# A change to a kernel

A Trainium2 kernel in raw Bass. Each change is traced through the code before it is run; then its result is given, and at the end why.

## The inputs

From the reference program:

~~~python
D_MODEL = 1024
BATCH = 1
SEQ = 1024
DEPTH = 1
HEAD_DIM = 64
FOX_HEADS = 8
FOX_WIDTH = FOX_HEADS * HEAD_DIM
MLSTM_HEADS = 8
MLSTM_QK_DIM = 32
MLSTM_V_DIM = 64
MLSTM_QK_WIDTH = MLSTM_HEADS * MLSTM_QK_DIM
MLSTM_V_WIDTH = MLSTM_HEADS * MLSTM_V_DIM
MIX_WIDTH = FOX_WIDTH + MLSTM_V_WIDTH
CONV_WIDTH = 4
FOX_BLOCK = 128
MLSTM_CHUNK = 64
SPLIT_WIDTHS = (FOX_WIDTH, FOX_WIDTH, FOX_WIDTH, FOX_HEADS,
                MLSTM_QK_WIDTH, MLSTM_QK_WIDTH, MLSTM_V_WIDTH,
                MLSTM_HEADS, MLSTM_HEADS, MLSTM_V_WIDTH)
IN_PROJ_WIDTH = sum(SPLIT_WIDTHS)
N_EXPERTS = 32
TOP_K = 4
D_EXPERT = D_MODEL
SWIGLU_ALPHA = 1.702
SWIGLU_LIMIT = 7.0
MOE_BLOCK = 128
NORM_EPS = 1e-5
kernel_name = "hymba_fox_mlstm_moe_layer"
_drawn_inputs = setup_inputs
def setup_inputs(seed: int = 0) -> dict:
    key = jax.random.key(seed)
    ks = jax.random.split(key, 20)
    n = jax.random.normal
    L = DEPTH
    return {
        "x": n(ks[0], (BATCH, SEQ, D_MODEL), jnp.float32),
        "attn_norm_w": 1.0 + 0.02 * n(ks[1], (L, D_MODEL), jnp.float32),
        "w_in": n(ks[2], (L, D_MODEL, IN_PROJ_WIDTH), jnp.float32) * D_MODEL ** -0.5,
        "fox_f_bias": 3.0 + 0.5 * n(ks[3], (L, FOX_HEADS), jnp.float32),
        "fox_q_norm_w": 1.0 + 0.02 * n(ks[4], (L, HEAD_DIM), jnp.float32),
        "fox_k_norm_w": 1.0 + 0.02 * n(ks[5], (L, HEAD_DIM), jnp.float32),
        "fox_out_norm_w": 1.0 + 0.02 * n(ks[6], (L, FOX_WIDTH), jnp.float32),
        "mlstm_conv_w": 0.5 * n(ks[7], (L, CONV_WIDTH, 2 * MLSTM_QK_WIDTH), jnp.float32),
        "mlstm_i_bias": 0.1 * n(ks[8], (L, MLSTM_HEADS), jnp.float32),
        "mlstm_f_bias": 3.0 + 0.5 * n(ks[9], (L, MLSTM_HEADS), jnp.float32),
        "mlstm_out_norm_w": 1.0 + 0.02 * n(ks[10], (L, MLSTM_V_WIDTH), jnp.float32),
        "w_out": n(ks[11], (L, MIX_WIDTH, D_MODEL), jnp.float32) * MIX_WIDTH ** -0.5,
        "moe_norm_w": 1.0 + 0.02 * n(ks[12], (L, D_MODEL), jnp.float32),
        "router_w": n(ks[13], (L, D_MODEL, N_EXPERTS), jnp.float32) * D_MODEL ** -0.5,
        "router_b": 0.01 * n(ks[14], (L, N_EXPERTS), jnp.float32),
        "expert_w_gate_up": n(ks[15], (L, N_EXPERTS, D_MODEL, 2 * D_EXPERT), jnp.float32) * D_MODEL ** -0.5,
        "expert_b_gate_up": 0.01 * n(ks[16], (L, N_EXPERTS, 2 * D_EXPERT), jnp.float32),
        "expert_w_down": n(ks[17], (L, N_EXPERTS, D_EXPERT, D_MODEL), jnp.float32) * D_EXPERT ** -0.5,
        "expert_b_down": 0.01 * n(ks[18], (L, N_EXPERTS, D_MODEL), jnp.float32),
    }
def setup_inputs(seed=0):
    import zlib
    import numpy as np
    out = dict(_drawn_inputs(seed))
    spreads = {}
    factors = {'mlstm_i_bias': 8.0, 'expert_b_gate_up': 8.0, 'expert_b_down': 8.0}
    for name, (base, spread) in spreads.items():
        noise = np.random.default_rng([zlib.crc32(name.encode()), seed]).standard_normal(out[name].shape)
        drawn = base * np.exp(spread * noise) if base else spread * noise
        out[name] = __import__('jax').numpy.asarray(drawn.astype(out[name].dtype))
    for name, factor in factors.items():
        out[name] = (out[name] * factor).astype(out[name].dtype)
    return out
~~~

## The kernel

This version passes the check below. Parts that the changes do not touch are left out, as marked.

~~~python
import math
import concourse.bass as bass
from concourse import mybir
P = 128
D = 1024
S = 1024
TT = S // P
KT = D // P
H = 8
HD = 64
QK = 32
AUG = HD + 2
SC = 2 * HD
VA = HD + 1
NE = 32
TOPK = 4
CH = 512
W_IN = 3096
EPS = 1e-5
ALPHA = 1.702
LIMIT = 7.0
NEG = -1e30
UN = 64
NW = 3 * UN
# ... lines 25 to 27 left out
NCH = 6
GU = 4
HC = CH // 2
C_FQ, C_FK, C_FV, C_FF, C_MQ, C_MV, C_MI, C_MF, C_MO = 0, 512, 1024, 1536, 1544, 2056, 2568, 2576, 2584
def layer_kernel(nc, A, out):
# ... lines 33 to 40 left out
    A_E = A_RAW + 48 * KB
# ... lines 42 to 44 left out
        def take(self, name, shape, dt=f32):
            n = 4
            for d in shape[1:]:
                n *= d
            t = nc.alloc_sbuf_tensor_at(name, shape, dt, offset=self.at)
            self.at += (n + 63) // 64 * 64
            assert self.at <= self.end, name
            return t
# ... lines 53 to 59 left out
    left = nc.sbuf_usable_end - A_E
    ext = Region(A_E, left)
    ident = ext.take("ident", [P, P])
    ones = ext.take("ones", [P, P])
    before = ext.take("before", [P, P])
# ... lines 65 to 95 left out
    bank_pairs = [nc.alloc_psum_tensor(f"banks{2 * i}_{2 * i + 1}", [P, 2 * CH], f32) for i in range(4)]
    ps = [bank_pairs[i // 2][:, (i % 2) * CH:(i % 2 + 1) * CH] for i in range(8)]
    def pair(i, n):
        return bank_pairs[i][:, 0:n]
# ... lines 100 to 126 left out
    def mm3(pe, o, lh, ll, rh, rl, start, stop):
        pe.matmul(o, lh, rh, start=start, stop=False)
        pe.matmul(o, lh, rl, start=False, stop=False)
        return pe.matmul(o, ll, rh, start=False, stop=stop)
# ... lines 131 to 153 left out
    def stage1():
        s_x = [sem("s1_x0"), sem("s1_x1")]
# ... lines 156 to 434 left out
    def stage2():
# ... lines 436 to 444 left out
        with nc.Block() as block:
# ... lines 446 to 496 left out
            def _(act):
# ... lines 498 to 500 left out
                def spread(t):
                    if t >= 2:
                        act.wait_ge(s_S, t - 1)
                    for h in range(H):
                        rows = slice(32 * (h % 4), 32 * (h % 4) + 32)
# ... lines 506 to 528 left out
            def _(dve):
# ... lines 530 to 563 left out
                for t in range(TT):
# ... lines 565 to 586 left out
                    for h in range(H):
                        j, g = h % 4, h // 4
                        rows, cols = slice(32 * j, 32 * j + 32), slice(j * VA, (j + 1) * VA)
# ... lines 590 to 692 left out
    def stage3():
# ... lines 694 to 701 left out
        with nc.Block() as block:
# ... lines 703 to 724 left out
            def _(pool):
# ... lines 726 to 742 left out
                def scale(t):
# ... lines 744 to 762 left out
            def _(act):
                act.activation(cneg[0:H], R[0:H], ACT.Copy, scale=-1.0).then_inc(s_cneg, 1)
                def turned(kind, i, g):
# ... lines 766 to 768 left out
                    if kind == "p":
# ... lines 770 to 773 left out
                        act.activation(PTS[:, slot % 4, 0, 0:w], b[:, 0:w * P].rearrange("p (j c) -> p j c", c=P), ACT.Copy).then_inc(s_hi, 1)
                    elif kind == "k":
                        act.activation(KA[:, 4 * g:4 * g + 4, tok(i)], b[:].rearrange("p (h c) -> p h c", h=4), ACT.Copy).then_inc(s_hi, 1)
                    else:
                        act.activation(QA[:, i % 2, 4 * g:4 * g + 4], b[:].rearrange("p (h c) -> p h c", h=4), ACT.Copy).then_inc(s_hi, 1)
                def values_hi(t):
                    act.wait_ge(s_vl[t % 2], 16 * (t // 2 + 1))
                    act.activation(VHL[:, t, :, 0], vraw[:, t % 2].rearrange("p (h d) -> p h d", h=H), ACT.Copy).then_inc(s_vhi, 1)
# ... lines 782 to 807 left out
            def _(dve):
                dve.tensor_copy(QB[HD:HD + 32].rearrange("p a h c -> p (a h c)"), bc(ones[HD:HD + 32, 0:1], [32, 2 * H * P])).then_inc(s_one, 1)
                dve.wait_ge(s_cneg, 1)
                dve.scalar_tensor_tensor(out=cneg2[0:H], in0=R[0:H], scalar=-1.0, in1=cneg[0:H].bitcast(f32), op0=ALU.mult, op1=ALU.subtract).then_inc(s_cneg, 1)
                def turned(kind, i, g):
# ... lines 813 to 815 left out
                    if kind == "p":
                        w = len(blocks_of(i // H, g))
                        at = PTS[:, PT_OF[kind, i, g] % 4]
                        dve.tensor_tensor(at[:, 1, 0:w], b[:, 0:w * P].rearrange("p (j c) -> p j c", c=P), at[:, 0, 0:w].bitcast(f32), ALU.subtract).then_inc(s_lo, 1)
                    elif kind == "k":
                        dve.tensor_tensor(KB_[0:HD, 4 * g:4 * g + 4, tok(i)], b[0:HD].rearrange("p (h c) -> p h c", h=4),
                                          KA[0:HD, 4 * g:4 * g + 4, tok(i)].bitcast(f32), ALU.subtract).then_inc(s_lo, 1)
                    else:
                        at = QA[HD:P, i % 2, 4 * g:4 * g + 4]
                        dve.tensor_tensor(at, b[HD:P].rearrange("p (h c) -> p h c", h=4), at.bitcast(f32), ALU.subtract).then_inc(s_lo, 1)
                def values_lo(t):
                    dve.wait_ge(s_vhi, t + 1)
                    dve.tensor_tensor(VHL[:, t, :, 1], vraw[:, t % 2].rearrange("p (h d) -> p h d", h=H), VHL[:, t, :, 0].bitcast(f32), ALU.subtract).then_inc(s_vlo, 1)
# ... lines 829 to 835 left out
                def outputs(t, g):
                    dve.wait_ge(s_pv, PT_OF["p", t * H + 4 * g + 3, t // 4] + 1)
                    dve.tensor_reduce(MIX[:, t, 4 * g * HD:(4 * g + 4) * HD].rearrange("p (h d) -> p h d", h=4),
                                      ps[6 + g].rearrange("p (h a d) -> p h d a", h=4, a=2), X, ALU.add).then_inc(s_o, 1)
# ... lines 840 to 845 left out
                def squares(t):
# ... lines 847 to 849 left out
                    dve.tensor_reduce(fsum[:, t % 2], osq[:].rearrange("p (h c) -> p h c", h=H), X, ALU.add).then_inc(s_fsum, 1)
# ... lines 851 to 964 left out
    def stage4():
# ... lines 966 to 968 left out
        s_wb, s_rw, s_x, s_st = s4("wb"), s4("rw"), [s4("x0"), s4("x1")], [s4("st0"), s4("st1")]
# ... lines 970 to 972 left out
        with nc.Block() as block:
            @block.sync
            def _(sp):
# ... lines 976 to 981 left out
                for t in range(TT + 1):
                    if t < TT:
                        if t >= 2:
                            sp.wait_ge(s_x1, t - 1)
                        sp.dma_start(xr[:, t % 2], x2[tok(t), :]).then_inc(s_x[t % 2], 16)
                    if t >= 1:
                        sp.wait_ge(s_x1, t)
                        sp.dma_start(dX1[tok(t - 1), :], x1[:, (t - 1) % 2]).then_inc(s_st[(t - 1) % 2], 16)
                        sp.wait_ge(s_h2, t)
                        sp.dma_start(dH2[tok(t - 1), :], h2[:, (t - 1) % 2]).then_inc(s_sh[(t - 1) % 2], 16)
                for i in range(2):
                    sp.wait_ge(s_st[i], 16 * TT // 2)
# ... lines 994 to 1002 left out
            def _(act):
                def mixed_hi(t):
# ... lines 1005 to 1007 left out
                    act.activation(XT[:, t % 2, 0].rearrange("p k c -> p (k c)"), pair(3, D), ACT.Copy).then_inc(s_mhi, 1)
                mixed_hi(0)
                for c in range(2):
                    for q in range(4):
                        act.wait_ge(s_raw[c][q], 16)
                        act.activation(WH[:, c, 2 * q:2 * q + 2], WRAW[:, c, 2 * q:2 * q + 2], ACT.Copy).then_inc(s_hi, 1)
                for t in range(TT + 1):
                    if t + 1 < TT:
                        mixed_hi(t + 1)
                    if t >= 1:
# ... lines 1018 to 1020 left out
                        act.activation(h2T[:].rearrange("p k c -> p (k c)"), pair(2, D), ACT.Copy).then_inc(s_h2T, 1)
# ... lines 1022 to 1027 left out
            def _(dve):
                def mixed_lo(t):
                    dve.wait_ge(s_mhi, t + 1)
                    dve.tensor_tensor(XT[:, t % 2, 1].rearrange("p k c -> p (k c)"), pair(3, D), XT[:, t % 2, 0].bitcast(f32).rearrange("p k c -> p (k c)"), ALU.subtract).then_inc(s_mlo, 1)
                mixed_lo(0)
                for c in range(2):
                    for q in range(4):
                        dve.wait_ge(s_hi, 4 * c + q + 1)
                        ks = slice(2 * q, 2 * q + 2)
                        dve.tensor_tensor(WL[:, c, ks], WRAW[:, c, ks], WH[:, c, ks].bitcast(f32), ALU.subtract).then_inc(s_w, 1)
                dve.wait_ge(s_wb, 16)
                dve.wait_ge(s_rw, 32)
                for t in range(TT):
# ... lines 1041 to 1043 left out
                    dve.wait_ge(s_x[t % 2], 16 * (t // 2 + 1))
                    if t >= 2:
                        dve.wait_ge(s_st[t % 2], 16 * (t // 2))
                        dve.wait_ge(s_ss, t - 1)
                    dve.tensor_tensor(x1[:, t % 2], xr[:, t % 2], pair(t % 2, D), ALU.add).then_inc(s_x1, 1)
# ... lines 1049 to 1054 left out
                    if t >= 1:
                        dve.wait_ge(s_l, t)
                        dve.tensor_tensor(logits[:, t - 1], ps[4][:, 0:NE], rb[:], ALU.add).then_inc(s_lg, 1)
                dve.wait_ge(s_l, TT)
                dve.tensor_tensor(logits[:, TT - 1], ps[4][:, 0:NE], rb[:], ALU.add).then_inc(s_lg, 1)
# ... lines 1060 to 1110 left out
    be = r5.take("be", [P, NE])
# ... lines 1112 to 1128 left out
    def stage5():
# ... lines 1130 to 1134 left out
        with nc.Block() as block:
            @block.sync
            def _(sp):
                sp.wait_ge(s_z, 1)
                sp.dma_start(dTok.rearrange("(s p) a -> s (p a)", p=UN), zrow[0:SBMAX + 2]).then_inc(s_zd, 16)
# ... lines 1140 to 1155 left out
                for i in range(2):
                    sp.dma_start(tokr[0:SBMAX, i * UN:(i + 1) * UN], units[i:i + SBMAX]).then_inc(s_tk, 16)
# ... lines 1158 to 1179 left out
            def _(dve):
# ... lines 1181 to 1184 left out
                dve.tensor_tensor(g4[:], m8[:, :, 0:TOPK], bc(m8[:, :, 0:1], [P, TT, TOPK]), ALU.subtract).then_inc(s_m, 1)
# ... lines 1186 to 1188 left out
                dve.tensor_reduce(selS[:], sel[:].rearrange("p (t k) e -> p t e k", k=TOPK), X, ALU.add).then_inc(s_sel, 1)
# ... lines 1190 to 1197 left out
                for j in range(1, S // UN):
                    link(dve.scalar_tensor_tensor(out=nb[:], in0=cnt, scalar=float(j * UN), in1=nb[:], op0=ALU.is_gt, op1=ALU.add))
                link(dve.tensor_tensor_scan(be[:], onesE[:], nb[:], 0.0, ALU.mult, ALU.add))
                link(dve.tensor_tensor(bs[:], be[:], nb[:], ALU.subtract))
                link(dve.scalar_tensor_tensor(out=rank[:], in0=bc(bs[:].unsqueeze(1), [P, TT, NE]), scalar=float(UN), in1=ps[0][:, 0:TT * NE].rearrange("p (t e) -> p t e", e=NE), op0=ALU.mult, op1=ALU.add))
                link(dve.tensor_tensor(rank[:], rank[:], tsum[:, 0:TT], ALU.add))
# ... lines 1204 to 1206 left out
                link(dve.tensor_reduce(posf[:], prod[:], X, ALU.add))
                dve.tensor_copy(pos[:], posf[:]).then_inc(s_pos, 1)
                link(dve.tensor_scalar(ns[:], nb[:], 0.0, None, ALU.is_gt))
                for j in range(3, S // UN, 3):
                    link(dve.scalar_tensor_tensor(out=ns[:], in0=nb[:], scalar=float(j), in1=ns[:], op0=ALU.is_gt, op1=ALU.add))
                link(dve.tensor_tensor_scan(se[:], onesE[:], ns[:], 0.0, ALU.mult, ALU.add))
                link(dve.tensor_scalar(le[:], se[:], srow[:, 0:1], None, ALU.is_le))
                link(dve.tensor_reduce(entf[:, 0:1], le[:], X, ALU.add))
                link(dve.tensor_scalar(entf[:, 0:1], entf[:, 0:1], float(NE - 1), None, ALU.min))
                link(dve.tensor_scalar(hot[:], iotaE[:], entf[:, 0:1], None, ALU.is_equal))
                link(dve.tensor_tensor(ns[:], ns[:], se[:], ALU.subtract))
                link(dve.scalar_tensor_tensor(out=ns[:], in0=ns[:], scalar=3.0, in1=bs[:], op0=ALU.mult, op1=ALU.add))
                link(dve.scalar_tensor_tensor(out=ns[:], in0=srow[:, 0:1].broadcast_to([P, NE]), scalar=3.0, in1=ns[:], op0=ALU.mult, op1=ALU.add))
                link(dve.tensor_tensor(ns[:], ns[:], hot[:], ALU.mult))
                link(dve.tensor_reduce(entf[:, 1:2], ns[:], X, ALU.add))
                link(dve.tensor_tensor(hot[:], be[:], hot[:], ALU.mult))
                link(dve.tensor_reduce(entf[:, 3:4], hot[:], X, ALU.add))
                link(dve.tensor_tensor(entf[:, 2:3], entf[:, 3:4], entf[:, 1:2], ALU.subtract))
# ... lines 1225 to 1228 left out
                dve.tensor_scalar(diag[:], ident[:, 0:SSB + 1], entf[:, 0:1], None, ALU.mult).then_inc(s_diag, 1)
                link(dve.memset(rowkey[:], -1.0))
                for g in range(4):
                    dve.tensor_scalar(rowkey[32 * g:32 * g + NE, g // 2:g // 2 + 1], srow[32 * g:32 * g + NE], -32.0 * g, None, ALU.add)
                dve.wait_ge(s_braw, 16 * 12)
                up = braw[0:64].rearrange("p (j g n) -> p j g n", j=3, g=2)[:, :, 1]
                dve.tensor_scalar(up, up, 1.0, None, ALU.add).then_inc(s_bt, 1)
                up = braw[64:128, HC:CH]
                dve.tensor_scalar(up, up, 1.0, None, ALU.add).then_inc(s_bt, 1)
                dve.wait_ge(s_bt, 2)
                dve.tensor_copy(btab[:], braw[:]).then_inc(s_bt, 1)
                dve.wait_ge(s_bt, 3)
                for at in (32, 96):
                    rows = slice(at, at + NE)
                    dve.tensor_tensor(btab[rows], braw[rows], btab[rows].bitcast(f32), ALU.subtract)
# ... lines 1244 to 1249 left out
                link(dve.tensor_reduce(gsum[:], g4[:], X, ALU.add))
# ... lines 1251 to 1260 left out
            def _(pe):
# ... lines 1262 to 1268 left out
                for g in range(2):
                    for i in range(2 * GU):
                        c, j = i // 2, i % 2
                        rows, at = slice(64 * (c // 3), 64 * (c // 3) + NE), (c % 3) * CH + g * HC + j * P
                        q, n = c // 3, 6 - 4 * (c // 3)
                        last = pe.transpose(ps[4 + q][:, (g * n + i % 6) * NE:(g * n + i % 6 + 1) * NE], braw[rows, at:at + P], ident[rows, rows])
                last.then_inc(s_bT, 1)
                pe.wait_ge(s_tk, 32)
                pe.transpose(ps[2][:, 0:SBMAX], tokr[0:SBMAX], ident[0:SBMAX, 0:SBMAX]).then_inc(s_tT, 1)
    w_gu = A["expert_w_gate_up"][0].rearrange("e (k p) n -> e p k n", p=P)
    w_dn = A["expert_w_down"][0].rearrange("e (k p) n -> e p k n", p=P)
    b_gu, b_dn = A["expert_b_gate_up"][0], A["expert_b_down"][0]
# ... lines 1281 to 1288 stand in the diff
    r6e = Region(ext.at, nc.sbuf_usable_end - ext.at)
    yb = r6e.take("yb", [P, 2, CH])
    btab = r6e.take("btab", [P, 3 * CH], f32r)
    hot_e = r6e.take("hot_e", [P, 2, P], f32r)
    r6t = Region(A_TR, 4 * KB)
    sg = r6t.take("sg", [P, 2, HC])
    qa = r6t.take("qa", [P, 2, HC])
    xg = r6e.take("xg", [P, 2, D])
# ... lines 1297 to 1301 left out
    HK = KT // 2
    TOP = ALPHA * LIMIT / (1.0 + math.exp(-ALPHA * LIMIT))
    s_raw = [nc.alloc_semaphore(f"s6_raw{i}") for i in range(3)]
    s_hi, s_w = nc.alloc_semaphore("s6_hi"), nc.alloc_semaphore("s6_w")
    def load(sp, c, e):
        for g in range(2):
            if c < GU:
                dst = RAW[:, c % 3, :, g * HC:(g + 1) * HC]
                src = w_gu[bass.ds(e, 1), :, :, g * D + c * HC:g * D + (c + 1) * HC]
            else:
                dst = RAW[:, c % 3, g * HK:(g + 1) * HK]
                src = w_dn[bass.ds(e, 1), :, g * HK:(g + 1) * HK, (c - GU) * CH:(c - GU + 1) * CH]
            sp.dma_start(dst, src.rearrange("a p k n -> p (a k) n")).then_inc(s_raw[c % 3], 16)
    def bias_of(c):
        if c < GU:
            return b_gu.rearrange("e (g n) -> e g n", g=2)[:, :, c * HC:(c + 1) * HC]
        return b_dn[:, (c - GU) * CH:(c - GU + 1) * CH]
    def bias_rows(rows, j, c):
        at = rows[:, j * CH:(j + 1) * CH]
        return at.rearrange("p (g n) -> p g n", g=2) if c < GU else at
    def split_hi(act, i, hf):
        ks = slice(hf * HK, (hf + 1) * HK)
        act.activation(VH[:, i, ks], RAW[:, i, ks], ACT.Copy).then_inc(s_hi, 1)
    def split_lo(dve, i, hf, rounded):
        dve.wait_ge(s_hi, rounded)
        ks = slice(hf * HK, (hf + 1) * HK)
        dve.tensor_tensor(VL[:, i, ks], RAW[:, i, ks], VH[:, i, ks].bitcast(f32), ALU.subtract).then_inc(s_w, 1)
    def stage6():
        def s6(n):
            return sem("s6_" + n)
        s_mm, s_ea, s_up = s6("mm"), s6("evict_act"), s6("up")
        s_waited = s6("waited")
        s_ic, s_xg, s_xT, s_xhi, s_x = s6("ic"), [s6("xg0"), s6("xg1")], s6("xT"), s6("xhi"), s6("x")
        s_a, s_aT, s_ahi, s_act = s6("a"), s6("aT"), s6("ahi"), s6("act")
        s_sg, s_clip = s6("sg"), s6("clip")
# ... lines 1337 to 1343 stand in the diff
            n = eng.value_load(nblk[0:1, 0:1], min_val=1, max_val=SSB)
            with eng.Fori(0, SSB) as s:
                with eng.If(s < n):
                    two = eng.value_load(tab[0:1, bass.ds(s, 1), 2:3], min_val=0, max_val=1)
# ... lines 1348 to 1354 left out
        with nc.Block() as block:
            @block.sync
            def _(sp):
                def wait(s_, value):
                    sp.wait_ge(s_, value)
                    sp.sem_inc(s_waited, 1)
# ... lines 1361 to 1365 left out
                def narrow(s):
                    e, en, fb = begin(s)
                    for c in range(NCH):
                        wait(s_w, s * N2 + (2 * (c + 2) + 2))
                        load(sp, (c + 5) % NCH, e if c == 0 else en)
                        if c >= GU:
                            wait(s_ea, s * N2 + (2 * c + 6))
                            for q in range(2):
                                at = (c - GU) * CH + q * HC
                                sp.dma_start(dY[bass.ds(fb * UN, P), at:at + HC], yb[:, c % 2, q * HC:(q + 1) * HC]).then_inc(s_st[c % 2], 16)
                def wide(s):
                    e, en, fb = begin(s)
                    for c in range(NCH):
                        wait(s_w, s * N2 + (2 * (c + 2) + 2))
# ... lines 1380 to 1386 stand in the diff
                for j in range(2):
                    sp.dma_start(dY[0:P, j * CH:(j + 1) * CH], yb[:, j]).then_inc(s_st[j], 16)
                for c in range(2):
                    sp.wait_ge(s_w, 2 * c + 2)
                    load(sp, c + 3, e0)
                n = superblocks(sp, narrow, wide)
                for i in range(3):
                    wait(s_raw[i], n * 64 + (64 if i < 2 else 32))
                for i in range(2):
                    wait(s_st[i], n * 32 + 16)
            @block.gpsimd
            def _(pool):
                def wait(s_, value):
                    pool.wait_ge(s_, value)
                    pool.sem_inc(s_waited, 1)
                def gather():
                    for h in range(2):
                        m = height(h)
                        pool.indirect_dma_start(xg[0:m, h], None, dH2, bass.IndirectOffsetOnAxis(ap=icur[0:m, 2 * h:2 * h + 1], axis=0)).then_inc(s_xg[h], 16)
                def biases(at, e, count):
                    pool.tensor_copy(bcur[:], btT[:, :, :, bass.ds(e, 1)].rearrange("p g i a -> p g (i a)")).then_inc(s_bcur, 1)
                    pool.tensor_copy(ecur[:], expert[:, at]).then_inc(s_ecur, 1)
                    wait(s_ecur, count)
                    pool.tensor_scalar(hot_e[:], bc(rowkey[:].unsqueeze(2), [P, 2, P]), ecur[:, 0:1], None, ALU.is_equal).then_inc(s_hot, 1)
                def begin(s):
                    fb = pool.value_load(tab[0:1, bass.ds(s + 1, 1), 1:2], min_val=0, max_val=SBMAX - 1)
                    en = pool.value_load(tab[0:1, bass.ds(s + 1, 1), 0:1], min_val=0, max_val=NE - 1)
                    wait(s_xT, s * 2 + 2)
                    wait(s_xg[1], s * 16 + 16)
                    pool.tensor_copy(icur[:], idxall[:, bass.ds(fb, 3)]).then_inc(s_ic, 1)
                    wait(s_ic, s + 2)
                    gather()
                    return en
                def narrow(s):
                    en = begin(s)
                    wait(s_bu, s + 1)
                    biases(bass.ds(s + 1, 1), en, s + 2)
                def wide(s):
                    en = begin(s)
                    for i in range(G2):
                        b = i % 2
                        wait(s_up, s * G2 + (i + 1))
                        wait(s_a, s * G2 + (2 + max(0, i - 1)))
                        pool.tensor_scalar(u1[:, b, 0:NW], zz[:, b, 1], LIMIT + 1.0, 1.0 - LIMIT, ALU.min, ALU.max).then_inc(s_clip, 1)
                    wait(s_bu, s + 1)
# ... lines 1432 to 1436 left out
                biases(slice(0, 1), e0, 1)
                n = superblocks(pool, narrow, wide)
                wait(s_xg[0], n * 16 + 16)
                wait(s_xg[1], n * 16 + 16)
# ... lines 1441 to 1455 stand in the diff
                def round_next(s, c, late=None):
                    act.wait_ge(s_mm, s * N2 + (2 * c + 2))
                    act.wait_ge(s_raw[c % 3], s * 64 + 32 * ((c + 3) // 3 + 1))
                    split_hi(act, c % 3, 0)
# ... lines 1460 to 1462 left out
                def narrow(s):
                    begin(s)
                    act.sem_inc(s_sg, G2)
                    for c in range(NCH):
# ... lines 1467 to 1470 left out
                        act.wait_ge(s_mm, s * N2 + (2 * c + 2))
                        if c < GU:
                            act.wait_ge(s_a, s * G2 + (2 + max(0, c - 1) * 2))
                            act.activation(sg[:, c % 2], ps[2 * (c % 2)][:, 0:HC], ACT.Silu, scale=ALPHA).then_inc(s_ea, 2)
                        else:
                            act.wait_ge(s_st[c % 2], s * 32 + 16)
                            act.activation(yb[:, c % 2], ps[2 * (c % 2)], ACT.Copy).then_inc(s_ea, 2)
                        if c == GU - 1:
                            round_next(s, c, lambda: act_hi(s, GU - 1))
                        else:
                            round_next(s, c)
# ... lines 1482 to 1487 stand in the diff
                        act.activation(lo2[:, b, 0], ps[2 * b][:, NW:2 * NW], ACT.Identity, bias=bcur[:, 0, i:i + 1])
                        act.activation(lo2[:, b, 1], ps[2 * b + 1][:, NW:2 * NW], ACT.Identity, bias=bcur[:, 1, i:i + 1]).then_inc(s_ea, 1)
                        if i >= 1:
                            pair_hi(s, i - 1)
                        act.wait_ge(s_up, s * G2 + (i + 1))
                        act.activation(sg[:, b, 0:NW], zz[:, b, 0], ACT.Silu, scale=ALPHA).then_inc(s_sg, 1)
                        if i == G2 - 1:
                            pair_hi(s, i)
                        if b == 1:
# ... lines 1497 to 1506 stand in the diff
                act.activation(warm[:], onec[:], ACT.Silu).then_inc(s_warm, 1)
                superblocks(act, narrow, wide)
# ... lines 1509 to 1531 stand in the diff
                            tokens_lo(c - GU, s * 2 + (c - GU + 3))
                        if 1 <= c < GU:
                            act_lo(s, c - 1)
                        if c != GU - 1:
                            second_half(s, c)
                        if c < GU:
                            dve.wait_ge(s_ea, s * N2 + (2 * c + 6))
                            dve.wait_ge(s_a, s * G2 + (2 + max(0, c - 1) * 2))
                            dve.tensor_scalar(u1[:, b], ps[2 * b][:, HC:CH], LIMIT + 1.0, 1.0 - LIMIT, ALU.min, ALU.max).then_inc(s_up, 2)
                            dve.wait_ge(s_up, s * G2 + (2 * c + 2))
                            dve.scalar_tensor_tensor(out=qa[:, b], in0=sg[:, b], scalar=TOP, in1=u1[:, b], op0=ALU.min, op1=ALU.mult).then_inc(s_a, 2)
                        if c == GU - 1:
                            second_half(s, c)
                            act_lo(s, c)
                        first_half(s, c)
                def wide(s):
# ... lines 1548 to 1554 stand in the diff
                        dve.wait_ge(s_sg, s * G2 + (i + 1))
                        dve.scalar_tensor_tensor(out=qa[:, b, 0:NW], in0=sg[:, b, 0:NW], scalar=TOP, in1=u1[:, b, 0:NW], op0=ALU.min, op1=ALU.mult).then_inc(s_a, 1)
                        if i == G2 - 1:
                            pair_lo(s, i)
                        if b == 0:
                            second_half(s, i // 2)
                        else:
                            first_half(s, i // 2)
# ... lines 1563 to 1573 stand in the diff
            @block.tensor
            def _(pe):
                def tokens(h, arrived, taken=None):
                    m = height(h)
                    pe.wait_ge(s_xg[h], arrived)
# ... lines 1579 to 1593 stand in the diff
                def turned(s, c):
                    pe.wait_ge(s_a, s * G2 + (2 + (c + 1) * 2))
                    pe.wait_ge(s_act, s * G2 + (2 + max(0, c - 1) * 2))
                    for j in range(2):
                        last = pe.transpose(ps[4 + c % 2][:, j * P:(j + 1) * P], qa[:, c % 2, j * P:(j + 1) * P], ident[:])
                    last.then_inc(s_aT, 2)
                def begin(s):
                    pe.wait_ge(s_x, s * 2 + 2)
# ... lines 1602 to 1637 stand in the diff
                            if j == 0 and k % HK == 0:
                                pe.wait_ge(s_w, s * N2 + (2 * c + 1 + k // HK))
                            for g in range(2):
# ... lines 1641 to 1672 stand in the diff
    yk = r7.take("yk", [P, YR, TOPK, D])
    acc = r7.take("acc", [P, TT, D])
    def stage7():
        def s7(n):
            return sem("s7_" + n)
        s_x, s_k, s_a, s_o = [s7("x0"), s7("x1")], [s7(f"y{i}") for i in range(YR)], s7("acc"), s7("out")
        with nc.Block() as block:
            @block.sync
            def _(sp):
                for t in range(TT):
                    if t >= 2:
                        sp.wait_ge(s_x[t % 2], 16 * (t // 2))
                    sp.dma_start(acc[:, t], dX1[tok(t), :]).then_inc(s_x[t % 2], 16)
# ... lines 1686 to 1697 left out
            def _(dve):
                for t in range(TT):
                    dve.wait_ge(s_x[t % 2], 16 * (t // 2 + 1))
                    dve.wait_ge(s_k[t % YR], 16 * TOPK * (t // YR + 1))
                    for k in range(TOPK):
                        dve.scalar_tensor_tensor(out=acc[:, t], in0=yk[:, t % YR, k], scalar=g4[:, t, k:k + 1], in1=acc[:, t],
                                                 op0=ALU.mult, op1=ALU.add).then_inc(s_a, 1)
# ... lines 1705 to 1725 left out
~~~

## The check

Each version is built for the chip and then run in the instruction-level simulator with its race detector on. The run must end, and the outputs must be finite and agree with the reference within bounds. A version can fail by a data race, a semaphore race, a deadlock, NaN or inf, wrong values, a read of memory that it has not written, or a refusal by the build. The simulator fills memory that was never written with NaN and refuses most reads of bytes that still belong to an earlier tile. The race detector takes semaphore waits and drains, with what follows from them, as order. Queue order serves between TensorE's matmuls and transposes, except in the row-tile case below; on another engine it does not order a compute instruction's write after an earlier compute instruction's read, whatever the distance. It also counts as data races, when nothing orders them, two engines on one PSUM bank and 32-partition quadrant, reads included; two matmuls from different row tiles of one tiling mode into one bank and quadrant; and two Pool instructions in which different Q7 cores both read or both write the same 16 partitions, the cores being counted from each operand's start partition. A wait on an engine's compute instruction covers its earlier compute instructions. Most reads of SBUF or PSUM bytes last written under another tensor's name are refused, padding included.

## Change 1, to the kernel above

~~~diff
--- before.py
+++ after.py
@@ -1281,8 +1281,8 @@
     r6 = Region(A_X, 128 * KB)
     VH = r6.take("VH", [P, 3, KT, CH], f32r)
     VL = r6.take("VL", [P, 3, KT, CH], f32r)
-    T2 = r6.take("T2", [P, 2, KT, NW], f32r)
-    A2 = r6.take("A2", [P, 2, KT, NW], f32r)
+    T2 = r6.take("T2", [P, KT, 2 * NW], f32r)
+    A2 = r6.take("A2", [P, KT, 2 * NW], f32r)
     lo2 = r6.take("lo2", [P, 2, 2, NW])
     zz = r6.take("zz", [P, 2, 2, NW])
     u1 = r6.take("u1", [P, 2, HC])
@@ -1337,7 +1337,12 @@
         s_ecur, s_hot, s_bcur, s_bu = s6("expert_now"), s6("hot"), s6("bias_now"), s6("bias_used")
         s_st, s_y0, s_warm = [s6("st0"), s6("st1")], s6("y0"), s6("warm")
         held.extend([*s_raw, s_hi, s_w])
+        s_yl = s6("left_rows")
         G2, N2 = 2 * GU, 2 * NCH
+        HI, LO = (slice(0, P), slice(P, NW)), (slice(NW + UN, 2 * NW), slice(NW, NW + UN))
+        HI_ALL, LEFT = slice(0, NW), slice(P, 2 * P)
+        yfold = lo2[0:UN].rearrange("p b g n -> p (b g n)")[:, 0:CH]
+        token_bank = (pair(3, KT * P), ps[4])
         def height(h):
             return P if h == 0 else UN
         def superblocks(eng, narrow, wide):
@@ -1380,7 +1385,10 @@
                         load(sp, (c + 5) % NCH, e if c == 0 else en)
                         if c >= GU:
                             for h in range(2):
-                                wait(s_ea, s * N2 + (2 * c + h + 5))
+                                if h == 0:
+                                    wait(s_ea, s * N2 + (2 * c + 5))
+                                else:
+                                    wait(s_yl, s * 2 + (c - GU + 3))
                                 sp.dma_start(dY[bass.ds(fb * UN + h * P, height(h)), (c - GU) * CH:(c - GU + 1) * CH], yb[0:height(h), h]).then_inc(s_st[h], 16)
                 e0 = sp.value_load(tab[0:1, 0, 0:1], min_val=0, max_val=NE - 1)
                 sp.wait_ge(s_y0, 1)
@@ -1441,15 +1449,14 @@
             @block.scalar
             def _(act):
                 def tokens_hi(h, count):
-                    m = height(h)
                     act.wait_ge(s_xT, count)
-                    act.activation(T2[:, 0, :, h * P:h * P + m], pair(3, KT * m).rearrange("p (k c) -> p k c", k=KT), ACT.Copy).then_inc(s_xhi, 1)
+                    act.activation(T2[:, :, HI[h]], token_bank[h].rearrange("p (k c) -> p k c", k=KT), ACT.Copy).then_inc(s_xhi, 1)
                 def act_hi(s, c):
                     act.wait_ge(s_aT, s * G2 + (c + 1) * 2)
-                    act.activation(A2[:, 0, 2 * c:2 * c + 2, 0:P], ps[4 + c % 2][:, 0:HC].rearrange("p (k c) -> p k c", k=2), ACT.Copy, scale=1.0 / ALPHA).then_inc(s_ahi, 2)
+                    act.activation(A2[:, 2 * c:2 * c + 2, HI[0]], ps[4 + c % 2][:, 0:HC].rearrange("p (k c) -> p k c", k=2), ACT.Copy, scale=1.0 / ALPHA).then_inc(s_ahi, 2)
                 def pair_hi(s, i):
                     act.wait_ge(s_a, s * G2 + (2 + i + 1))
-                    act.activation(A2[:, 0, i], qa[:, i % 2, 0:NW], ACT.Copy, scale=1.0 / ALPHA).then_inc(s_ahi, 1)
+                    act.activation(A2[:, i, HI_ALL], qa[:, i % 2, 0:NW], ACT.Copy, scale=1.0 / ALPHA).then_inc(s_ahi, 1)
                 def begin(s):
                     act.wait_ge(s_warm, s + 1)
                     act.activation(warm[:], onec[:], ACT.Silu).then_inc(s_warm, 1)
@@ -1482,6 +1489,7 @@
                 def wide(s):
                     begin(s)
                     act.wait_ge(s_bcur, s + 1)
+                    act.wait_ge(s_yl, s * 2 + 2)
                     for i in range(G2):
                         b = i % 2
                         act.wait_ge(s_mm, s * N2 + (i + 1))
@@ -1497,10 +1505,12 @@
                             round_next(s, i // 2)
                     for c in range(GU, NCH):
                         tokens_hi(c - GU, s * 2 + (c - GU + 3))
-                        for h in range(2):
-                            act.wait_ge(s_mm, s * N2 + (2 * c + h + 1))
-                            act.wait_ge(s_st[h], s * 32 + (32 if c > GU else 16))
-                            act.activation(yb[0:height(h), h], ps[2 * (c % 2) + h][0:height(h)], ACT.Copy).then_inc(s_ea, 1)
+                        act.wait_ge(s_mm, s * N2 + (2 * c + 1))
+                        act.wait_ge(s_st[0], s * 32 + (32 if c > GU else 16))
+                        act.activation(yb[:, 0], ps[2 * (c % 2)], ACT.Copy).then_inc(s_ea, 1)
+                        act.wait_ge(s_mm, s * N2 + (2 * c + 2))
+                        act.wait_ge(s_yl, s * 2 + (c - GU + 2))
+                        act.activation(yfold, ps[2 * (c % 2) + 1][UN:2 * UN], ACT.Copy).then_inc(s_ea, 1)
                         round_next(s, c)
                 tokens_hi(0, 1)
                 tokens_hi(1, 2)
@@ -1509,23 +1519,25 @@
             @block.vector
             def _(dve):
                 def tokens_lo(h, count):
-                    m = height(h)
                     dve.wait_ge(s_xhi, count)
-                    dve.tensor_tensor(T2[:, 1, :, h * P:h * P + m], pair(3, KT * m).rearrange("p (k c) -> p k c", k=KT), T2[:, 0, :, h * P:h * P + m].bitcast(f32), ALU.subtract).then_inc(s_x, 1)
+                    dve.tensor_tensor(T2[:, :, LO[h]], token_bank[h].rearrange("p (k c) -> p k c", k=KT), T2[:, :, HI[h]].bitcast(f32), ALU.subtract).then_inc(s_x, 1)
                 def act_lo(s, c):
                     dve.wait_ge(s_ahi, s * G2 + (c + 1) * 2)
-                    dve.scalar_tensor_tensor(out=A2[:, 1, 2 * c:2 * c + 2, 0:P], in0=ps[4 + c % 2][:, 0:HC].rearrange("p (k c) -> p k c", k=2), scalar=1.0 / ALPHA,
-                                             in1=A2[:, 0, 2 * c:2 * c + 2, 0:P].bitcast(f32), op0=ALU.mult, op1=ALU.subtract).then_inc(s_act, 2)
+                    dve.scalar_tensor_tensor(out=A2[:, 2 * c:2 * c + 2, LO[0]], in0=ps[4 + c % 2][:, 0:HC].rearrange("p (k c) -> p k c", k=2), scalar=1.0 / ALPHA,
+                                             in1=A2[:, 2 * c:2 * c + 2, HI[0]].bitcast(f32), op0=ALU.mult, op1=ALU.subtract).then_inc(s_act, 2)
                 def pair_lo(s, i):
                     dve.wait_ge(s_ahi, s * G2 + (i + 1))
-                    dve.scalar_tensor_tensor(out=A2[:, 1, i], in0=qa[:, i % 2, 0:NW], scalar=1.0 / ALPHA,
-                                             in1=A2[:, 0, i].bitcast(f32), op0=ALU.mult, op1=ALU.subtract).then_inc(s_act, 1)
+                    for h in range(2):
+                        last = dve.scalar_tensor_tensor(out=A2[:, i, LO[h]], in0=qa[:, i % 2, HI[h]], scalar=1.0 / ALPHA,
+                                                        in1=A2[:, i, HI[h]].bitcast(f32), op0=ALU.mult, op1=ALU.subtract)
+                    last.then_inc(s_act, 1)
                 def second_half(s, c):
                     split_lo(dve, (c + 2) % 3, 1, s * N2 + (2 * (c + 2) + 2))
                 def first_half(s, c):
                     split_lo(dve, c % 3, 0, s * N2 + (2 * (c + 3) + 1))
                 def narrow(s):
                     dve.sem_inc(s_clip, G2)
+                    dve.sem_inc(s_yl, 2)
                     for c in range(NCH):
                         b = c % 2
                         if c >= GU:
@@ -1548,7 +1560,9 @@
                     for i in range(G2):
                         b = i % 2
                         dve.wait_ge(s_ea, s * N2 + (i + 5))
-                        dve.tensor_tensor(zz[:, b], bank_pairs[b].rearrange("p (g n) -> p g n", g=2)[:, :, 0:NW], lo2[:, b], ALU.add).then_inc(s_up, 1)
+                        sums = bank_pairs[b].rearrange("p (g n) -> p g n", g=2)
+                        dve.tensor_tensor(zz[:, b, :, HI[0]], sums[:, :, HI[0]], lo2[:, b, :, UN:NW], ALU.add)
+                        dve.tensor_tensor(zz[:, b, :, HI[1]], sums[:, :, HI[1]], lo2[:, b, :, 0:UN], ALU.add).then_inc(s_up, 1)
                         if i >= 1:
                             pair_lo(s, i - 1)
                         dve.wait_ge(s_clip, s * G2 + (i + 1))
@@ -1563,11 +1577,15 @@
                     for c in range(GU, NCH):
                         tokens_lo(c - GU, s * 2 + (c - GU + 3))
                         second_half(s, c)
+                        dve.wait_ge(s_ea, s * N2 + (2 * c + 6))
+                        dve.wait_ge(s_st[1], s * 32 + (32 if c > GU else 16))
+                        dve.tensor_tensor(yb[0:UN, 1], ps[2 * (c % 2) + 1][0:UN], yfold, ALU.add).then_inc(s_yl, 1)
                         first_half(s, c)
                 dve.memset(yb[:], 0.0).then_inc(s_y0, 1)
                 dve.sem_inc(s_a, 2)
                 dve.sem_inc(s_ea, 4)
                 dve.sem_inc(s_act, 2)
+                dve.sem_inc(s_yl, 2)
                 tokens_lo(0, 1)
                 tokens_lo(1, 2)
                 superblocks(dve, narrow, wide)
@@ -1579,15 +1597,19 @@
                     if taken is not None:
                         pe.wait_ge(s_x, taken)
                         pe.sem_inc(s_waited, 1)
-                    per = CH // m
                     for k in range(KT):
-                        last = pe.transpose(ps[6 + k // per][:, (k % per) * m:(k % per + 1) * m], xg[0:m, h, k * P:(k + 1) * P], ident[0:m, 0:m])
+                        last = pe.transpose(token_bank[h][:, k * m:(k + 1) * m], xg[0:m, h, k * P:(k + 1) * P], ident[0:m, 0:m])
                     last.then_inc(s_xT, 1)
-                def product(s, o, c, m, left, ks):
+                def product(s, o, c, left, ks):
                     for k in ks:
                         if k % HK == 0:
                             pe.wait_ge(s_w, s * N2 + (2 * c + 1 + k // HK))
-                        last = mm3(pe, o, left[:, 0, k, m], left[:, 1, k, m], VH[:, c % 3, k], VL[:, c % 3, k], False, k == KT - 1)
+                        last = mm3(pe, o, left[:, k, HI[0]], left[:, k, LO[0]], VH[:, c % 3, k], VL[:, c % 3, k], False, k == KT - 1)
+                    return last
+                def left_product(o, c, ks):
+                    for k in ks:
+                        pe.matmul(o, A2[:, k, LEFT], VL[:, c % 3, k], start=k == 0, stop=False)
+                        last = pe.matmul(o, A2[:, k, LEFT], VH[:, c % 3, k], start=False, stop=k == KT - 1)
                     return last
                 def bias_in(o, c, m):
                     return pe.matmul(o, hot_e[:, c // 3, 0:m], btab[:, (c % 3) * CH:(c % 3 + 1) * CH], start=True, stop=False)
@@ -1602,36 +1624,36 @@
                     pe.wait_ge(s_hot, s + 1)
                 def narrow(s):
                     begin(s)
-                    rows = slice(0, P)
                     for c in range(NCH):
                         if c >= GU:
-                            tokens(c - GU, s * 16 + 32, s * 2 + (c - GU + 2))
+                            tokens(c - GU, s * 16 + 32, s * 2 + 2)
                         pe.wait_ge(s_ea, s * N2 + (2 * c + 2))
                         if c >= 2:
                             pe.wait_ge(s_up, s * G2 + 2 * (c - 1))
                         o = ps[2 * (c % 2)]
                         biased = bias_in(o, c, P)
                         if c < GU:
-                            product(s, o, c, rows, T2, range(KT)).then_inc(s_mm, 2)
+                            product(s, o, c, T2, range(KT)).then_inc(s_mm, 2)
                             if c >= 1:
                                 turned(s, c - 1)
                         elif c == GU:
                             pe.wait_ge(s_act, s * G2 + (2 + (GU - 2) * 2))
-                            product(s, o, c, rows, A2, range(HK))
+                            product(s, o, c, A2, range(HK))
                             turned(s, GU - 1)
                             pe.wait_ge(s_act, s * G2 + (2 + (GU - 1) * 2))
-                            product(s, o, c, rows, A2, range(HK, KT - 2))
+                            product(s, o, c, A2, range(HK, KT - 2))
                             pe.wait_ge(s_act, s * G2 + (2 + G2))
-                            product(s, o, c, rows, A2, range(KT - 2, KT)).then_inc(s_mm, 2)
+                            product(s, o, c, A2, range(KT - 2, KT)).then_inc(s_mm, 2)
                         else:
                             biased.then_inc(s_bu, 1)
-                            product(s, o, c, rows, A2, range(KT)).then_inc(s_mm, 2)
+                            product(s, o, c, A2, range(KT)).then_inc(s_mm, 2)
                 def wide(s):
                     begin(s)
                     for i in range(G2):
                         c, j = i // 2, i % 2
                         if i < 2:
                             pe.wait_ge(s_ea, s * N2 + (2 * i + 2))
+                            pe.wait_ge(s_yl, s * 2 + (i + 1))
                         else:
                             pe.wait_ge(s_up, s * G2 + (i - 1))
                         for k in range(KT):
@@ -1641,32 +1663,34 @@
                                 o = ps[2 * j + g]
                                 col = slice(g * HC + j * P, g * HC + (j + 1) * P)
                                 if k == KT - 1:
-                                    pe.matmul(o[:, 0:NW], VL[:, c % 3, k, col], T2[:, 0, k], start=False, stop=False)
-                                last = pe.matmul(o[:, 0:2 * NW].rearrange("p (a n) -> p a n", a=2), VH[:, c % 3, k, col], T2[:, :, k], start=k == 0, stop=k == KT - 1)
+                                    pe.matmul(o[:, HI_ALL], VL[:, c % 3, k, col], T2[:, k, HI_ALL], start=False, stop=False)
+                                last = pe.matmul(o[:, 0:2 * NW], VH[:, c % 3, k, col], T2[:, k], start=k == 0, stop=k == KT - 1)
                                 if k < KT - 1:
-                                    pe.matmul(o[:, 0:NW], VL[:, c % 3, k, col], T2[:, 0, k], start=False, stop=False)
+                                    pe.matmul(o[:, HI_ALL], VL[:, c % 3, k, col], T2[:, k, HI_ALL], start=False, stop=False)
                         last.then_inc(s_mm, 1)
                     pe.sem_inc(s_aT, G2)
                     for c in range(GU, NCH):
-                        tokens(c - GU, s * 16 + 32, s * 2 + (c - GU + 2))
+                        tokens(c - GU, s * 16 + 32, s * 2 + 2)
                         pe.wait_ge(s_up, s * G2 + (c - GU + 7))
-                        for h in range(2):
-                            m = height(h)
-                            o = ps[2 * (c % 2) + h][0:m]
-                            biased = bias_in(o, c, m)
-                            if c == NCH - 1 and h == 1:
-                                biased.then_inc(s_bu, 1)
-                            if c == GU and h == 0:
-                                pe.wait_ge(s_act, s * G2 + (2 + HK))
-                                product(s, o, c, slice(0, m), A2, range(HK))
-                                for k in range(HK, KT):
-                                    pe.wait_ge(s_act, s * G2 + (2 + k + 1))
-                                    last = product(s, o, c, slice(0, m), A2, [k])
-                            else:
-                                last = product(s, o, c, slice(h * P, h * P + m), A2, range(KT))
-                            last.then_inc(s_mm, 1)
+                        o = ps[2 * (c % 2)]
+                        bias_in(o, c, P)
+                        if c == GU:
+                            pe.wait_ge(s_act, s * G2 + (2 + HK))
+                            product(s, o, c, A2, range(HK))
+                            for k in range(HK, KT):
+                                pe.wait_ge(s_act, s * G2 + (2 + k + 1))
+                                last = product(s, o, c, A2, [k])
+                        else:
+                            last = product(s, o, c, A2, range(KT))
+                        last.then_inc(s_mm, 1)
+                        o = ps[2 * (c % 2) + 1]
+                        left_product(o, c, range(KT - 1))
+                        biased = pe.matmul(o[0:UN], hot_e[:, c // 3, 0:UN], btab[:, (c % 3) * CH:(c % 3 + 1) * CH], start=False, stop=False)
+                        if c == NCH - 1:
+                            biased.then_inc(s_bu, 1)
+                        left_product(o, c, [KT - 1]).then_inc(s_mm, 1)
                 tokens(0, 16)
-                tokens(1, 16, 1)
+                tokens(1, 16)
                 superblocks(pe, narrow, wide)
     YR = 4
     r7 = Region(A_X, 128 * KB)
~~~

### Trace

1. Hunks in order.
- T2/A2 become `[P, KT, 2 * NW]`, the same bytes.
- New `s_yl`, `HI` (0:128, 128:192), `LO` (256:384, 192:256), `HI_ALL` 0:192 and `LEFT` 128:256. `yfold` aliases lo2; `token_bank` is banks 6/7 and bank 4.
- SP: the h=1 store waits on `s_yl`.
- ACT: token and activation writes are re-sliced, wide waits `s_yl`, and the output becomes yb[:,0] plus `yfold`.
- DVE: re-sliced low parts, zz in two adds, a fold add into yb[0:64,1], and `sem_inc(s_yl, 2)` in narrow and at the start.
- PE: tokens go to `token_bank`, `left_product` is new, a bias matmul falls mid-group, and both tokens waits are `s*2 + 2`.

2. Layout. Row k holds hi0 0:128, hi1 128:192, lo1 192:256, lo0 256:384. T2 writers: ACT fills HI[0], HI[1]; DVE fills LO[0], LO[1]. All 384 columns are written before `begin` passes `s_x >= s*2+2`. Are the sums matched? `lo2` takes PSUM columns 192:384, so lo2 0:64 is lo1 and 64:192 is lo0. The zz adds use `lo2[..., UN:NW]` with HI[0] (128 wide) and `0:UN` with HI[1] (64 wide). They match, and the gate and up biases still arrive in lo2.

3. The wide matmul writes `o[:, 0:384]`, 1536 bytes, one bank, with start at k==0. The VL product adds to 0:192 afterwards; at k=7 it precedes the stop. Correct.

4. A2 in wide. ACT writes `A2[:, i, HI_ALL]`. DVE writes LO[0] and LO[1] by two instructions; the second increments `s_act`, and a wait on it covers the first. LEFT is then fully written. In narrow only HI[0]/LO[0] are written and only those are read by `product`.

5. `left_product`. Stationary LEFT has 128 columns: output rows 0:64 get hi·(VL+VH), rows 64:128 get lo·(VL+VH). Their sum is the full product. k=0 has start, clearing the whole bank for all four quadrants. The bias matmul, start=False, writes o[0:64] after those bits are set, so it accumulates; both use 128 contraction rows, hence one row tile. k=7 closes the group. Is VL/VH present? `product` for the same c came first and waited `s_w` for both halves. Is A2 complete? At c=4 the preceding loop reached `s_act >= 8s+10`, all eight.

6. Fold. ACT reads PSUM partitions 64:128 and writes lo2 partitions 0:64. ACT accesses PSUM and SBUF, 64 partitions from quadrant starts; the Trainium skill states no rule that input and output quadrants must agree on ScalarE, and its VectorE hold model treats them separately. DVE then adds one PSUM operand and one SBUF operand, both at partition 0, into yb[0:64,1]: legal.

7. lo2 hazards. yfold covers flat columns 0:512, so b=0 whole and part of b=1. The last zz reader is i=7; ACT waited `s_up >= 8s+8` inside i=7, which also orders its own lo2 writes. yfold at c=5 waits `s_yl >= 2s+3`, after the c=4 fold. The next wide waits `s_yl >= 2s'+2`, all folds. These close.

8. Counts of `s_yl`: 2 initially, 2 per block. s=0 wide: fold c=4 gives 3, c=5 gives 4. SP waits 3 then 4. PE in the next wide (s=1) waits 3 for banks 0/1 and 4 for banks 2/3, matching the fold readers. `s_ea`: 4, then 8 from the i loop, 4 from outputs, 12 per block. SP h=0 at c=4 waits 13, DVE fold waits 14: right. A middle block s=5 adds 60 and 10 uniformly; the last is alike.

9. yb. Wide DVE write waits `s_st[1] >= 32s+16`, then 32s+32; each block adds 32 per semaphore after the initial 16. A narrow predecessor's ACT write went through its store; a narrow successor's ACT write waits 32s+16. Ordered.

10. Token banks. tokens(1) writes bank 4. Narrow: bank 4 is used by turned(0), turned(2); PE at c=4 waits all of `s_act`, then tokens(1) runs at c=5. Next narrow: turned(0) follows `begin`, whose `s_x` wait covers tokens_lo(1). Banks 6/7: `s_x >= 2s+2` covers the previous readers. So the weaker wait for h=1 suffices. The eight 64-column slices fill 512 columns. At start bank 4 was stage 5's, in an earlier block.
The startup call loses one `s_waited` increment; no printed line waits on it.

11. T2 rewriting by ACT needs T2 reads finished: `s_xT` is raised by PE transposes issued after those matmuls. Closed in both paths.

12. Zone banks in wide: c=4 uses banks 0/1 after `s_up >= 8s+7` (zz i=6), c=5 uses 2/3 after 8s+8 (zz i=7). The increment sits on the second zz add, covering both.

13. Deadlock? DVE c=4 runs tokens_lo, second_half (chunk 6) and then the fold, which waits for ACT's `s_ea` 12s+14. ACT needs `s_mm` 2c+2 and `s_yl` 2s+2, already present. PE needs nothing from this fold. SP c=4 waits `s_w` 12s+14, raised before the fold; its store frees DVE's c=5 `s_st[1]` wait. Chunks 7 and 8, needed by round_next 4 and 5, were loaded at SP c=2 and c=3. No cycle.

14. Can narrow's `dve.sem_inc(s_yl, 2)` overtake the preceding wide's last fold? The fold (c=5) raises 2s+3 to 2s+4, and SP waits 2s+4. After it DVE runs first_half(s,5), whose `s_hi` wait comes from ACT's round_next and does not depend on the fold's completion. No printed wait on DVE proves that fold finished before the sem_inc. The Trainium skill warns that a sequencer-only increment may fire before earlier engine work completes. For the check, however, a wait on an engine's compute instruction covers its earlier compute instructions; whether that extends to this sem_inc is not settled by printed lines, and superblocks' lines 1348 to 1354 are left out. This stays an open risk, not a shown failure. In the other sem_inc pairs the earlier increments are waited for: `s_sg` through `s_a`, `s_clip` by DVE itself, `s_aT` through `s_act`.

15. Weighing. Layout, arithmetic, banks, counts and progress all close. The riskiest new access is the h=1 store of yb[0:64,1], closed by `wait(s_yl, s * 2 + (c - GU + 3))`, with the step 14 weakness on wide-to-narrow transitions as a possible semaphore race. Expected forecast: the version passes.

Verdict before the run: it passes the check (chance of passing: 71 in 100).

### Result

The version failed with a semaphore race.

~~~text
SemaphoreRace: DVE (I-9109) increments semaphore 129:s6_left_rows from 6 to 8 and is not ordered after SP (I-8103)'s wait for it >= 6, which can be met by DVE (I-9102) (incremented it to 6) and also by this update: on hardware the wait may pass after either.
~~~

## Trying a fix

Step 14 found it: I-9102 is wide block 1's c=5 fold, raising s_yl to 6; I-8103 is SP's wait for 6; I-9109 is block 2's narrow `dve.sem_inc(s_yl, 2)`, 6 to 8. Waiting for `s * 2 + 2` first orders it after I-9102.

~~~diff
--- before.py
+++ after.py
@@ -1538,4 +1538,5 @@
                 def narrow(s):
                     dve.sem_inc(s_clip, G2)
+                    dve.wait_ge(s_yl, s * 2 + 2)
                     dve.sem_inc(s_yl, 2)
                     for c in range(NCH):
~~~

Two initial counts and two per block make 2s+2 at the start of block s, so the wait is met by earlier folds or increments and depends on nothing in block s: no deadlock. It orders the bare increment after the last fold, hence after every increment that SP's waits counted. Wide folds are already chained through s_ea. What remains is a data hazard or semaphore fault in the reworked banks that this message hid. Chance of passing: 86 in 100.

The patched version passed the check.

The run confirms that the added wait removes the reported race; the patched version was not run on a chip. It cures the fault: DVE raises the count in bulk only once its own folds have raised it. The rest of the change stays. What it gives up is that DVE, after `dve.sem_inc(s_clip, G2)` in `narrow`, may no longer go on while that fold is still in flight. The printed bulk increments of `s_clip` and `s_sg` need no such wait.

## Why change 1 failed

An increment that a `wait_ge` did not count but that could also meet it is safe only when it is ordered after the wait or after the increments that the wait counted; the race detector's message applies that rule. Before the change the second store waited on `s_ea`, which `narrow` does not raise in bulk.

A chip is exposed too. The Trainium skill's PSUM page says that sequencer-only instructions wait for earlier ones to be dispatched, not completed. SP could then store `yb[0:height(h), h]` before the fold has landed.

The trace in hindsight. Step 14 found the exact pair and then left it as "an open risk, not a shown failure". It leaned on the rule that "a wait on an engine's compute instruction covers its earlier compute instructions". A `sem_inc` is not a wait, and the step itself had noted that no DVE wait proves the fold finished.

Putting numbers in would have settled it: with block 1 wide SP waits for 6, and with block 2 narrow DVE adds 2 to a count that may still be 5, and 7 meets that wait as well. The same step had the right contrast, since DVE waits for all wide `s_clip` increments before the next `dve.sem_inc(s_clip, G2)`, while the failing version has no such wait for `s_yl`. Step 15 then called it a "possible semaphore race" yet forecast a pass, although the check fails a version for a semaphore race. Its statements that the counts close and that the h=1 store is "closed by `wait(s_yl, s * 2 + (c - GU + 3))`" are false: at c=5 the bulk increment of a narrow block that follows can meet that wait too.

To carry over. When one branch of a loop replaces an engine's completion increments by a bulk `sem_inc`, check that the bulk increment is ordered after the waits that it could meet, or after the increments that they counted. Position in the DVE queue gave neither here; a wait by DVE for its last real increment gives the second.
